# Moving the per-window combine-weight rows of the expert phase from the Vector engine to GpSimd

A Trainium2 kernel in raw Bass, reviewed for correctness before it was run.

## The reference

~~~python
import jax, jax.numpy as jnp
from jax import lax
import numpy as np
D_MODEL = 1024
BATCH = 1
SEQ = 256
DEPTH = 1
CHUNK = 64
Q_BLOCK = 128
EPS = 1e-6
CONV_WIDTH = D_MODEL
CONV_K = 3
N_HEADS = D_MODEL // 128
QK_NOPE = 128
QK_ROPE = 64
QK_HEAD = QK_NOPE + QK_ROPE
V_HEAD = D_MODEL // N_HEADS
Q_LORA = (3 * D_MODEL) // 8
KV_LORA = D_MODEL // 4
ROPE_BASE = 10000.0
COL_SIZES = (CONV_WIDTH, CONV_WIDTH, CONV_WIDTH, Q_LORA, KV_LORA, QK_ROPE, D_MODEL, D_MODEL)
D_IN_ALL = sum(COL_SIZES)
COL_SPLITS = tuple(int(v) for v in np.cumsum(COL_SIZES)[:-1])
N_GROUPS = 4
EXPERTS_PER_GROUP = 8
N_EXPERTS = N_GROUPS * EXPERTS_PER_GROUP
TOP_K = 2
D_EXPERT = D_MODEL // 4
kernel_name = 'hybrid_conv_mla_hmoe_block'
def rms_norm(x, g):
    xf = x.astype(jnp.float32)
    y = xf * lax.rsqrt(jnp.mean(xf * xf, axis=-1, keepdims=True) + EPS)
    return (y * g.astype(jnp.float32)).astype(x.dtype)
def rope_tables(positions):
    inv = ROPE_BASE ** (-jnp.arange(0, QK_ROPE, 2, dtype=jnp.float32) / QK_ROPE)
    ang = positions.astype(jnp.float32)[..., None] * inv
    return jnp.cos(ang)[:, :, None, :], jnp.sin(ang)[:, :, None, :]
def apply_rope(x, cos, sin):
    xf = x.astype(jnp.float32)
    x1, x2 = xf[..., :QK_ROPE // 2], xf[..., QK_ROPE // 2:]
    out = jnp.concatenate([x1 * cos - x2 * sin, x2 * cos + x1 * sin], axis=-1)
    return out.astype(x.dtype)
def short_causal_conv(u, w):
    S = u.shape[1]
    up = jnp.pad(u, ((0, 0), (CONV_K - 1, 0), (0, 0)))
    y = up[:, 0:S] * w[0]
    for k in range(1, CONV_K):
        y = y + up[:, k:k + S] * w[k]
    return y
def chunk_causal_attention(q, k, v):
    S = q.shape[1]
    scale = QK_HEAD ** -0.5
    outs = []
    for i in range(S // Q_BLOCK):
        q0 = i * Q_BLOCK
        kend = q0 + Q_BLOCK
        qb = q[:, q0:kend]
        kb = k[:, :kend]
        vb = v[:, :kend]
        s = jnp.einsum('bqhd,bkhd->bhqk', qb, kb).astype(jnp.float32) * scale
        q_chunk = (q0 + jnp.arange(Q_BLOCK)) // CHUNK
        k_chunk = jnp.arange(kend) // CHUNK
        mask = k_chunk[None, :] <= q_chunk[:, None]
        s = jnp.where(mask, s, jnp.finfo(jnp.float32).min)
        p = jax.nn.softmax(s, axis=-1).astype(v.dtype)
        outs.append(jnp.einsum('bhqk,bkhd->bqhd', p, vb))
    return jnp.concatenate(outs, axis=1)
def mla_branch(q_lat, kv_lat, k_rope_raw, cos, sin, q_a_norm_g, w_q_b, kv_a_norm_g, w_kv_b, q_norm_g, k_norm_g):
    B, S = q_lat.shape[0], q_lat.shape[1]
    q = (rms_norm(q_lat, q_a_norm_g) @ w_q_b).reshape(B, S, N_HEADS, QK_HEAD)
    q = rms_norm(q, q_norm_g)
    q = jnp.concatenate([q[..., :QK_NOPE], apply_rope(q[..., QK_NOPE:], cos, sin)], axis=-1)
    kv = (rms_norm(kv_lat, kv_a_norm_g) @ w_kv_b).reshape(B, S, N_HEADS, QK_NOPE + V_HEAD)
    k_nope, v = kv[..., :QK_NOPE], kv[..., QK_NOPE:]
    k_rope = jnp.broadcast_to(k_rope_raw[:, :, None, :], (B, S, N_HEADS, QK_ROPE))
    k = rms_norm(jnp.concatenate([k_nope, k_rope], axis=-1), k_norm_g)
    k = jnp.concatenate([k[..., :QK_NOPE], apply_rope(k[..., QK_NOPE:], cos, sin)], axis=-1)
    o = chunk_causal_attention(q, k, v)
    return o.reshape(B, S, N_HEADS * V_HEAD)
def hierarchical_moe(h, w_rg, b_rg, w_re, b_re, w_gate, w_up, w_down):
    B, S = h.shape[0], h.shape[1]
    g_logits = (h @ w_rg).astype(jnp.float32) + b_rg.astype(jnp.float32)
    g_prob = jax.nn.softmax(g_logits, axis=-1)
    g_onehot = jax.nn.one_hot(jnp.argmax(g_logits, axis=-1), N_GROUPS, dtype=jnp.float32)
    p_group = jnp.sum(g_prob * g_onehot, axis=-1)
    e_logits = ((h @ w_re).astype(jnp.float32) + b_re.astype(jnp.float32)).reshape(B, S, N_GROUPS, EXPERTS_PER_GROUP)
    e_sel = jnp.sum(e_logits * g_onehot[..., None], axis=-2)
    e_prob = jax.nn.softmax(e_sel, axis=-1)
    top_v, top_i = lax.top_k(e_prob, TOP_K)
    top_v = top_v / jnp.sum(top_v, axis=-1, keepdims=True)
    w_local = jnp.sum(jax.nn.one_hot(top_i, EXPERTS_PER_GROUP, dtype=jnp.float32) * top_v[..., None], axis=-2)
    comb = (g_onehot[..., :, None] * w_local[..., None, :] * p_group[..., None, None]).astype(h.dtype)
    out = jnp.zeros_like(h)
    for g in range(N_GROUPS):
        a = jax.nn.silu(jnp.einsum('bsd,edf->bsef', h, w_gate[g])) * jnp.einsum('bsd,edf->bsef', h, w_up[g])
        a = a * comb[:, :, g, :, None]
        out = out + jnp.einsum('bsef,efd->bsd', a, w_down[g])
    return out
def setup_inputs(seed: int = 0) -> dict:
    key = jax.random.key(seed)
    ks = jax.random.split(key, 24)
    f32 = jnp.float32
    nrm = lambda k, shape, s: jax.random.normal(k, shape, f32) * s
    L = DEPTH
    x = jax.random.normal(ks[0], (BATCH, SEQ, D_MODEL), f32)
    c = jax.random.normal(ks[1], (BATCH, D_MODEL), f32)
    offsets = jax.random.randint(ks[2], (BATCH, 1), 0, 4096, dtype=jnp.int32)
    positions = (offsets + jnp.arange(SEQ, dtype=jnp.int32)[None, :]).astype(jnp.int32)
    return {
        'x': x,
        'c': c,
        'positions': positions,
        'w_ada': nrm(ks[3], (L, D_MODEL, 6 * D_MODEL), D_MODEL ** -0.5),
        'b_ada': nrm(ks[4], (L, 6 * D_MODEL), 0.01),
        'norm1_g': 1.0 + nrm(ks[5], (L, D_MODEL), 0.02),
        'w_in': nrm(ks[6], (L, D_MODEL, D_IN_ALL), D_MODEL ** -0.5),
        'conv_w': nrm(ks[7], (L, CONV_K, CONV_WIDTH), CONV_K ** -0.5),
        'q_a_norm_g': 1.0 + nrm(ks[8], (L, Q_LORA), 0.02),
        'w_q_b': nrm(ks[9], (L, Q_LORA, N_HEADS * QK_HEAD), Q_LORA ** -0.5),
        'kv_a_norm_g': 1.0 + nrm(ks[10], (L, KV_LORA), 0.02),
        'w_kv_b': nrm(ks[11], (L, KV_LORA, N_HEADS * (QK_NOPE + V_HEAD)), KV_LORA ** -0.5),
        'q_norm_g': 1.0 + nrm(ks[12], (L, QK_HEAD), 0.02),
        'k_norm_g': 1.0 + nrm(ks[13], (L, QK_HEAD), 0.02),
        'w_o': nrm(ks[14], (L, D_MODEL, D_MODEL), D_MODEL ** -0.5),
        'norm2_g': 1.0 + nrm(ks[15], (L, D_MODEL), 0.02),
        'w_router_group': nrm(ks[16], (L, D_MODEL, N_GROUPS), D_MODEL ** -0.5),
        'b_router_group': nrm(ks[17], (L, N_GROUPS), 0.01),
        'w_router_expert': nrm(ks[18], (L, D_MODEL, N_EXPERTS), D_MODEL ** -0.5),
        'b_router_expert': nrm(ks[19], (L, N_EXPERTS), 0.01),
        'w_exp_gate': nrm(ks[20], (L, N_GROUPS, EXPERTS_PER_GROUP, D_MODEL, D_EXPERT), D_MODEL ** -0.5),
        'w_exp_up': nrm(ks[21], (L, N_GROUPS, EXPERTS_PER_GROUP, D_MODEL, D_EXPERT), D_MODEL ** -0.5),
        'w_exp_down': nrm(ks[22], (L, N_GROUPS, EXPERTS_PER_GROUP, D_EXPERT, D_MODEL), D_EXPERT ** -0.5),
    }
def reference(x, c, positions, w_ada, b_ada, norm1_g, w_in, conv_w, q_a_norm_g, w_q_b, kv_a_norm_g, w_kv_b,
              q_norm_g, k_norm_g, w_o, norm2_g, w_router_group, b_router_group, w_router_expert, b_router_expert,
              w_exp_gate, w_exp_up, w_exp_down):
    cos, sin = rope_tables(positions)
    c_act = jax.nn.silu(c)
    for l in range(DEPTH):
        mod = (c_act @ w_ada[l] + b_ada[l])[:, None, :]
        shift1, scale1, gate1, shift2, scale2, gate2 = jnp.split(mod, 6, axis=-1)
        h = rms_norm(x, norm1_g[l]) * (1.0 + scale1) + shift1
        z = h @ w_in[l]
        zx, zb, zc, q_lat, kv_lat, k_rope_raw, zg_conv, zg_mla = jnp.split(z, COL_SPLITS, axis=-1)
        y_conv = zb * short_causal_conv(zc * zx, conv_w[l])
        y_mla = mla_branch(q_lat, kv_lat, k_rope_raw, cos, sin, q_a_norm_g[l], w_q_b[l], kv_a_norm_g[l],
                           w_kv_b[l], q_norm_g[l], k_norm_g[l])
        merged = jax.nn.sigmoid(zg_conv) * y_conv + jax.nn.sigmoid(zg_mla) * y_mla
        x = x + gate1 * (merged @ w_o[l])
        h2 = rms_norm(x, norm2_g[l]) * (1.0 + scale2) + shift2
        y_moe = hierarchical_moe(h2, w_router_group[l], b_router_group[l], w_router_expert[l], b_router_expert[l],
                                 w_exp_gate[l], w_exp_up[l], w_exp_down[l])
        x = x + gate2 * y_moe
    return x
_drawn_inputs = setup_inputs
def setup_inputs(seed=0):
    import zlib
    import numpy as np
    out = dict(_drawn_inputs(seed))
    spreads = {}
    factors = {'q_a_norm_g': 8.0,
     'kv_a_norm_g': 8.0,
     'q_norm_g': 8.0,
     'k_norm_g': 8.0,
     'b_router_group': 24.895,
     'b_router_expert': 19.973,
     'norm2_g': 4.406}
    for name, (base, spread) in spreads.items():
        noise = np.random.default_rng([zlib.crc32(name.encode()), seed]).standard_normal(out[name].shape)
        drawn = base * np.exp(spread * noise) if base else spread * noise
        out[name] = __import__('jax').numpy.asarray(drawn.astype(out[name].dtype))
    for name, factor in factors.items():
        out[name] = (out[name] * factor).astype(out[name].dtype)
    return out
~~~

## The kernel before

This version passed the check below.

Parts that the change does not touch are left out, as marked.

~~~python
from contextlib import ExitStack
import concourse.bass as bass
from concourse import mybir
F32 = mybir.dt.float32
I32 = mybir.dt.int32
ACT = mybir.ActivationFunctionType
ALU = mybir.AluOpType
AX_X = mybir.AxisListType.X
PI = 3.14159265358979
P = 128
D = 1024
T = 256
KT = D // P
TT = T // P
HEADS = 8
NOPE, ROPE = 128, 64
QK = NOPE + ROPE
QL, KVL = 384, 256
GROUPS, PER_GROUP = 4, 8
EXPERTS = GROUPS * PER_GROUP
FF = 256
SLOTS = 2 * T
WIN = 32
EPS = 1e-6
LOW = -1.0e30
CHUNK = 64
SMALL_WIDTHS = (("b_ada", 48), ("g1", KT), ("g2", KT), ("c", KT), ("g_qa", 3), ("g_kva", 2),
                ("gq_nope", 1), ("gk_nope", 1), ("gq_rope", 1), ("gk_rope", 1), ("conv", 3 * KT),
                ("b_router", 36), ("w_router", KT * 36))
CONST_WIDTHS = (("ident", P), ("before", P), ("swap", P), ("slot_no", WIN), ("lane_no", 1), ("mask", T),
# ... lines 31 to 37 left out
SMALL, N_SMALL = places(SMALL_WIDTHS)
CONST, N_CONST = places(CONST_WIDTHS)
ADA_ITEMS, ADA_TILES = 12, 4
ADA_COLS = KT * ADA_TILES * P
LAT_TILES = 5
LAT_COLS = KT * (LAT_TILES * P + ROPE)
CONV_COLS = KT * 5 * P
WQ_AT = CONV_COLS
WKV_AT = WQ_AT + 3 * QK
MIX_COLS = WKV_AT + 2 * 256
WO_COLS = KT * 4 * P
GU_COLS = 2 * KT * FF
DOWN_COLS = (FF // P) * D
EX_SLOTS = 6
OWN = 4
WINDOWS = EXPERTS + SLOTS // WIN
def block_kernel(nc, xT_d, pos_d, small_d, const_d, ada_d, lat_d, mix_d, wo_d, gu_d, down_d, out_d):
    with ExitStack() as ctx:
        def sb(name, shape, dt=F32):
            return ctx.enter_context(nc.sbuf_tensor(name, shape, dt))
        def sem(name):
            return ctx.enter_context(nc.semaphore(name))
        ps = ctx.enter_context(nc.psum_tensor("ps", [P, 8, 512], F32))
# ... lines 61 to 72 left out
        eps_1 = sb("eps_1", [P, 1])
        c_rep = sb("c_rep", [P, KT, WIN])
        mod = sb("mod", [P, 48])
        a12 = sb("a12", [P, 2, KT])
# ... lines 77 to 113 left out
        work_at[0] = 0
        sel = piece(TT * WIN).rearrange("p (t n) -> p t n", t=TT)
        sel_both = piece(4 * WIN).rearrange("p (c t n) -> p c t n", c=2, t=TT)
        rows_sb = piece(T)
        xw = piece(KT * WIN).rearrange("p (k n) -> p k n", k=KT)
        gu_sb = piece(P)
        silu_t = piece(2 * WIN)
        act_t = piece(2 * WIN)
        ycomb = piece(2 * T)
        y_sb, comb = ycomb[:, 0:T], ycomb[:, T:2 * T]
        slot_row = piece(2 * T)
        weight_row = piece(2 * T)
        comb_both = piece(2 * T)
        slot_now = piece(WIN)
        lane_now = piece(1)
        wins = piece(3 * EXPERTS)
        lg = piece(72).rearrange("p (t n) -> p t n", t=TT)
        r2s = piece(T)
# ... lines 132 to 136 left out
        slots = piece(64).rearrange("p (t n) -> p t n", t=TT)
        slot_oh = piece(128).rearrange("p (c t n) -> p c t n", c=2, t=TT)
        slot_tok = piece(4).rearrange("p (c t) -> p c t", c=2)
        cnt = piece(EXPERTS)
        table = sb("table", [1, EXPERTS + 1], I32)
        ada_beside = wex[:, OWN - 1, 0:ADA_COLS]
        ada_rows = wex[:, OWN - 1, GU_COLS:GU_COLS + P]
        def sm(name, i=0, n=None, parts=P):
            a, w = SMALL[name]
            return small[0:parts, a + i:a + i + (n or w)]
        def co(name, parts=P):
            a, w = CONST[name]
            return const[0:parts, a:a + w]
        ident, before = co("ident"), co("before")
        x_landed, small_landed, const_landed, pos_landed = sem("x_landed"), sem("small_landed"), sem("const_landed"), sem("pos_landed")
        mix_landed = [sem("mix_landed0"), sem("mix_landed1")]
        ada_landed = [sem(f"ada_landed{s}") for s in range(4)]
        ada_done = sem("ada_done")
        gu_landed = [sem(f"gu_landed{s}") for s in range(EX_SLOTS)]
        down_landed = [sem(f"down_landed{s}") for s in range(EX_SLOTS)]
        dve_step = sem("dve_step")
        setup_done = sem("setup_done")
        c_ready, xsq_ready, xss_ready, r1_ready = sem("c_ready"), sem("xsq_ready"), sem("xss_ready"), sem("r1_ready")
        h_ready = sem("h_ready")
        lat_ready, lat_sq_ready, lat_ss_ready, lat_rms_ready = sem("lat_ready"), sem("lat_sq_ready"), sem("lat_ss_ready"), sem("lat_rms_ready")
        angles_ready, trig_ready = sem("angles_ready"), sem("trig_ready")
        krope_ready, kswap_ready, lat_norm_ready = sem("krope_ready"), sem("kswap_ready"), sem("lat_norm_ready")
        qk_ready, qr_ready, v_ready = sem("qk_ready"), sem("qr_ready"), sem("v_ready")
        sq_ready, v_copied, qx_ready = sem("sq_ready"), sem("v_copied"), sem("qx_ready")
        kss_ready, qss_ready, swap_ready = sem("kss_ready"), sem("qss_ready"), sem("swap_ready")
        rk_sqrt, qs_sqrt, kq_ready = sem("rk_sqrt"), sem("qs_sqrt"), sem("kq_ready")
        zxc_ready, zx_copied, u_done = sem("zxc_ready"), sem("zx_copied"), sem("u_done")
        s_ready, max_ready, exp_done, p_ready = sem("s_ready"), sem("max_ready"), sem("exp_done"), sem("p_ready")
        zbg_ready, conv_gate_ready, y_done = sem("zbg_ready"), sem("conv_gate_ready"), sem("y_done")
        pT_ready, pT_copied = sem("pT_ready"), sem("pT_copied")
        zgm_ready, mla_gate_ready = sem("zgm_ready"), sem("mla_gate_ready")
        o_ready, merged_ready = sem("o_ready"), sem("merged_ready")
        wo_ready, x2_ready, x2sq_ready, x2ss_ready, r2_ready, h2_ready = (sem("wo_ready"), sem("x2_ready"), sem("x2sq_ready"), sem("x2ss_ready"), sem("r2_ready"), sem("h2_ready"))
        h2_scaled = sem("h2_scaled")
        lg_ready, h2r_ready, h2r_copied = sem("lg_ready"), sem("h2r_ready"), sem("h2r_copied")
        gdiff_ready, gexp_ready, ediff_ready, eexp_ready = sem("gdiff_ready"), sem("gexp_ready"), sem("ediff_ready"), sem("eexp_ready")
        onehot_ready, rank_ready, table_ready = sem("onehot_ready"), sem("rank_ready"), sem("table_ready")
        w_tok_ready, slot_tok_ready, spread_ready, spread_copied = sem("w_tok_ready"), sem("slot_tok_ready"), sem("spread_ready"), sem("spread_copied")
        y_cleared = sem("y_cleared")
        ada_copied, ada_turned = sem("ada_copied"), sem("ada_turned")
        mod_ready = sem("mod_ready")
        xw_ready, gu_ready, gu_copied, gu_turned = sem("xw_ready"), sem("gu_ready"), sem("gu_copied"), sem("gu_turned")
        silu_done, act_done, down_ready = sem("silu_done"), sem("act_done"), sem("down_ready")
        sel_pair, sel_ready, comb_pair, comb_ready = sem("sel_pair"), sem("sel_ready"), sem("comb_pair"), sem("comb_ready")
        rows_ready, rows_copied, rows_turned = sem("rows_ready"), sem("rows_copied"), sem("rows_turned")
        y_copied, combined = sem("y_copied"), sem("combined")
        out_done, out_stored = sem("out_done"), sem("out_stored")
        MIX0 = 1
        WO0 = MIX0 + HEADS
        block = ctx.enter_context(nc.Block())
        def windows_before(eng, e):
            return eng.value_load(table[0:1, bass.ds(e, 1)], min_val=0, max_val=WINDOWS)
        @block.sync
        def _(sp):
            sp.dma_start(small[:], small_d).then_inc(small_landed, 16)
            def ada_load(n):
                sp.dma_start(wex[:, n, 0:ADA_COLS], ada_d[n]).then_inc(ada_landed[n], 16)
            def expert_load(s):
                sp.dma_start(ex_place[s][:, 0:GU_COLS], gu_d[s]).then_inc(gu_landed[s], 16)
                sp.dma_start(ex_place[s][:, GU_COLS:], down_d[s]).then_inc(down_landed[s], 16)
            def ring(n, dst_cols, src):
                before_it = n - 2
                if before_it == 0:
                    sp.wait_ge(lat_ready, 1)
                elif before_it >= MIX0:
                    sp.wait_ge(zgm_ready, before_it - MIX0 + 1)
                sp.dma_start(wmix[:, n % 2, 0:dst_cols], src).then_inc(mix_landed[n % 2], 16)
            ada_load(0)
            sp.dma_start(xT[:], xT_d).then_inc(x_landed, 16)
            sp.dma_start(const[:], const_d).then_inc(const_landed, 16)
            sp.dma_start(posi, pos_d).then_inc(pos_landed, 16)
            for n in range(1, 4):
                ada_load(n)
            ring(0, LAT_COLS, lat_d)
            for j in range(HEADS):
                ring(MIX0 + j, MIX_COLS, mix_d[j])
                sp.wait_ge(ada_done, 4 + j)
                sp.dma_start(ada_beside, ada_d[4 + j]).then_inc(ada_landed[3], 16)
                if 1 <= j < OWN:
                    expert_load(j - 1)
            for n in range(2):
                ring(WO0 + n, WO_COLS, wo_d[n])
            sp.wait_ge(ada_turned, 1 + HEADS)
            expert_load(OWN - 1)
            for n in range(2):
                sp.wait_ge(wo_ready, n + 1)
                expert_load(OWN + n)
            sp.wait_ge(table_ready, 1)
            def next_expert(s, e):
                upto = windows_before(sp, e + 1)
                sp.wait_ge(gu_ready, upto)
                sp.dma_start(ex_place[s][:, 0:GU_COLS], gu_d[e + EX_SLOTS]).then_inc(gu_landed[s], 16)
                sp.wait_ge(down_ready, upto)
                sp.dma_start(ex_place[s][:, GU_COLS:], down_d[e + EX_SLOTS]).then_inc(down_landed[s], 16)
            for e in range(EXPERTS - EX_SLOTS):
                next_expert(e % EX_SLOTS, e)
            for m in range(KT):
                sp.wait_ge(out_done, m + 1)
                sp.dma_start(out_d[m], xT[:, m, :]).then_inc(out_stored, 16)
            sp.wait_ge(out_stored, 16 * KT)
        @block.scalar
        def _(act):
            act.wait_ge(small_landed, 16)
            nc.scalar.activation(c_rep[:], sm("c").unsqueeze(2).broadcast_to([P, KT, WIN]), ACT.Silu).then_inc(c_ready, 1)
            act.wait_ge(x_landed, 16)
            nc.scalar.activation(merged, xT[:], ACT.Square).then_inc(xsq_ready, 1)
            act.wait_ge(angles_ready, 1)
            nc.scalar.activation(sin_t[:], sin_t[:], ACT.Sin)
            nc.scalar.activation(cos_t[:], cos_t[:], ACT.Sin).then_inc(trig_ready, 1)
            act.wait_ge(xss_ready, 1)
            act.wait_ge(setup_done, 4)
            nc.scalar.activation(rms[:, 0:T], ps[:, 3, 0:T], ACT.Sqrt, bias=eps_1[:], scale=1.0 / D).then_inc(r1_ready, 1)
            act.wait_ge(ada_done, 4)
            nc.scalar.copy(act2[:, 8:10, :].rearrange("p a n -> p (a n)"), ps[:, 0, :]).then_inc(ada_copied, 1)
            act.wait_ge(lat_ready, 1)
            nc.scalar.activation(merged[:, 0:2, :], ps[:, 1, :], ACT.Square)
            nc.scalar.activation(merged[:, 2:4, :], ps[:, 2, :], ACT.Square)
            nc.scalar.activation(merged[:, 4, :], ps[:, 4, 0:T], ACT.Square)
            nc.scalar.activation(k_rope_sq[:], ps[0:ROPE, 4, T:2 * T], ACT.Square).then_inc(lat_sq_ready, 1)
            act.wait_ge(lat_ss_ready, 1)
            nc.scalar.activation(rms[:, 0:T], ps[:, 3, 0:T], ACT.Sqrt, bias=eps_1[:], scale=1.0 / QL)
            nc.scalar.activation(rms[:, T:2 * T], ps[:, 3, T:2 * T], ACT.Sqrt, bias=eps_1[:], scale=1.0 / KVL).then_inc(lat_rms_ready, 1)
            with act.Fori(0, HEADS // 2) as i:
                for half in range(2):
                    n = i * 2 + (half + 1)
                    act.wait_ge(qk_ready, n)
                    nc.scalar.activation(q_sq, ps[:, 0, 0:T], ACT.Square)
                    nc.scalar.activation(k_sq, ps[:, 0, T:2 * T], ACT.Square)
                    act.wait_ge(qr_ready, n)
                    nc.scalar.activation(qr_sq, ps[0:ROPE, 1, 0:T], ACT.Square).then_inc(sq_ready, 1)
                    act.wait_ge(v_ready, n)
                    nc.scalar.copy(v_sb, ps[:, 2, 0:2 * P].rearrange("p (a b) -> p a b", a=2)).then_inc(v_copied, 1)
                    act.wait_ge(kss_ready, n)
                    nc.scalar.activation(rk_s, ps[:, 3, 0:T], ACT.Sqrt, bias=eps_1[:], scale=1.0 / QK).then_inc(rk_sqrt, 1)
                    act.wait_ge(qss_ready, n)
                    nc.scalar.activation(stat[:, 0:2], ps[:, 4, 0:2], ACT.Sqrt, bias=eps_q[:], scale=1.0).then_inc(qs_sqrt, 1)
                    act.wait_ge(zxc_ready, n)
                    nc.scalar.copy(zx, ps[:, 5, 0:T]).then_inc(zx_copied, 1)
                    act.wait_ge(max_ready, n + 1)
                    nc.scalar.activation(probs[:, 0:P], scores[:, 0:P], ACT.Exp, bias=stat[:, 6:7], scale=stat[:, 2:3], accum_out=stat[:, 8:9])
                    nc.scalar.activation(probs[:, P:P + T], scores[:, P:P + T], ACT.Exp, bias=stat[:, 7:8], scale=stat[:, 3:4], accum_out=stat[:, 9:10]).then_inc(exp_done, 1)
                    act.wait_ge(ada_done, n + 4)
                    nc.scalar.copy(ada_rows, ps[:, 0, 0:P]).then_inc(ada_copied, 1)
                    act.wait_ge(zbg_ready, n)
                    nc.scalar.activation(t_gate, ps[:, 6, T:2 * T], ACT.Tanh, scale=0.5).then_inc(conv_gate_ready, 1)
                    act.wait_ge(pT_ready, n)
                    nc.scalar.copy(pT, ps[:, 4, 0:P + T]).then_inc(pT_copied, 1)
                    act.wait_ge(zgm_ready, n)
                    nc.scalar.activation(m_gate, ps[:, 7, 0:T], ACT.Tanh, scale=0.5).then_inc(mla_gate_ready, 1)
# ... lines 291 to 306 left out
            act.wait_ge(spread_ready, 1)
            nc.scalar.copy(weight_row, ps[:, 2, :]).then_inc(spread_copied, 1)
            act.wait_ge(spread_ready, 2)
            nc.scalar.copy(slot_row, ps[:, 1, :]).then_inc(spread_copied, 1)
            act.wait_ge(y_cleared, 1)
            act.sem_inc(y_copied, 1)
            act.wait_ge(table_ready, 1)
            with act.Fori(0, windows_before(act, EXPERTS)) as n:
                act.wait_ge(gu_turned, n + 1)
                nc.scalar.activation(silu_t, ps[:, 1, 0:2 * WIN], ACT.Silu).then_inc(silu_done, 1)
                act.wait_ge(combined, n + 1)
                act.wait_ge(down_ready, n + 1)
                nc.scalar.copy(y_sb, ps[:, 2, 0:T]).then_inc(y_copied, 1)
        @block.tensor
        def _(pe):
            def mm(out, lhsT, rhs, start, stop, **kw):
                return nc.tensor.matmul(out, lhsT, rhs, start=start, stop=stop, **kw)
            def ada_item(items, out):
                w = items.rearrange("p (k c) -> p k c", k=KT)
                for k in range(KT):
                    for q in range(4):
                        last = mm(out[q * WIN:(q + 1) * WIN, :], c_rep[:, k, :], w[:, k, q * P:(q + 1) * P], k == 0, k == KT - 1)
                return last
            pe.wait_ge(c_ready, 1)
# ... lines 331 to 340 left out
            pe.wait_ge(const_landed, 16)
            rows = act2[:, 8:10, :].rearrange("p a n -> p (a n)")
            for a in range(4):
                last = nc.tensor.transpose(ps[:, 1, a * P:(a + 1) * P], rows[:, a * P:(a + 1) * P], ident)
            last.then_inc(ada_turned, 1)
            pe.wait_ge(mix_landed[0], 16)
# ... lines 347 to 364 left out
            pe.wait_ge(lat_norm_ready, 1)
            with pe.Fori(0, HEADS // 2) as i:
                for half in range(2):
                    done = i * 2 + half
# ... lines 369 to 471 left out
            def gather(n):
                pe.wait_ge(sel_ready, n + 1)
                for t in range(TT):
                    for q in range(4):
                        last = mm(ps[q * WIN:(q + 1) * WIN, 3, 0:T], sel[:, t, :], h2_rows[:, t, q * T:(q + 1) * T], t == 0, t == TT - 1)
                last.then_inc(rows_ready, 1)
            def turn_rows(n):
# ... lines 479 to 481 left out
            def combine(n):
                pe.wait_ge(y_copied, n + 1)
                pe.wait_ge(comb_ready, n + 1)
                for h in range(2):
                    for q in range(4):
                        last = mm(ps[:, 4 + q, h * T:(h + 1) * T], y_sb[q * WIN:(q + 1) * WIN, h * P:(h + 1) * P], comb[q * WIN:(q + 1) * WIN, :],
                                  False, True, skip_group_check=True)
                last.then_inc(combined, 1)
            def window(place, use, n):
                wgu = ex_place[place][:, 0:GU_COLS].rearrange("p (k c) -> p k c", k=KT)
# ... lines 492 to 494 left out
                for k in range(KT):
                    for q in range(4):
                        last = mm(ps[q * WIN:(q + 1) * WIN, 0, 0:P], xw[:, k, :], wgu[:, k, q * P:(q + 1) * P], k == 0, k == KT - 1)
                last.then_inc(gu_ready, 1)
                gather(n + 1)
# ... lines 500 to 505 left out
                for f in range(2):
                    for q in range(4):
                        last = mm(ps[q * WIN:(q + 1) * WIN, 2, 0:T], act_t[:, f * WIN:(f + 1) * WIN], wdn[:, f, q * T:(q + 1) * T], f == 0, f == 1)
                last.then_inc(down_ready, 1)
            gather(0)
            turn_rows(0)
            pe.wait_ge(spread_copied, 2)
            pe.wait_ge(table_ready, 1)
            upto = 0
            for e in range(EXPERTS):
                at, upto = upto, windows_before(pe, e + 1)
                with pe.Fori(at, upto) as n:
                    window(e % EX_SLOTS, 16 * (e // EX_SLOTS + 1), n)
            combine(upto)
        @block.vector
        def _(dve):
            v = nc.vector
            chain = [0, None]
            def step_value(k):
                return k if chain[1] is None else chain[1] + k
            def link(ins):
                chain[0] += 1
# ... lines 528 to 536 left out
            MAGIC = 1.5 * 2.0 ** 23
            dve.wait_ge(pos_landed, 16)
            dve.wait_ge(const_landed, 16)
            link(v.tensor_copy(posf, posi))
            link(v.tensor_scalar(posf, posf, co("inv_freq", ROPE), None, ALU.mult))
            for out, quarter in ((sin_t, 0.0), (cos_t, 0.25)):
                link(v.tensor_scalar(out[:], posf, 1.0 / (2 * PI), quarter, ALU.mult, ALU.add))
                link(v.tensor_scalar(out[:], out[:], MAGIC, None, ALU.add))
                link(v.tensor_scalar(out[:], out[:], MAGIC, None, ALU.subtract))
                link(v.scalar_tensor_tensor(rope_t, out[:], -C1, posf, ALU.mult, ALU.add))
                link(v.scalar_tensor_tensor(rope_t, out[:], -C2, rope_t, ALU.mult, ALU.add))
                link(v.scalar_tensor_tensor(rope_t, out[:], -C3, rope_t, ALU.mult, ALU.add))
                link(v.tensor_scalar(rope_t, rope_t, 2 * PI * quarter, None, ALU.add))
                last = v.tensor_scalar(out[:], rope_t, 3.141592, -3.141592, ALU.min, ALU.max)
                if quarter:
# ... lines 552 to 559 left out
            dve.wait_ge(ada_turned, 1)
            link(v.tensor_tensor(mod[:, 0:16], ps[:, 1, :].rearrange("p (a c) -> p a c", c=WIN)[:, :, 0:1].rearrange("p a c -> p (a c)"), sm("b_ada", 0, 16), ALU.add))
            link(v.scalar_tensor_tensor(a12[:, 0, :], mod[:, 8:16], 1.0, sm("g1"), ALU.add, ALU.mult))
            for k in range(KT):
                v.tensor_scalar(hT[:, k, :], hT[:, k, :], a12[:, 0, k:k + 1], mod[:, k:k + 1], ALU.mult, ALU.add).then_inc(h_ready, 1)
            dve.wait_ge(lat_sq_ready, 1)
            v.tensor_scalar(k_r, ps[0:ROPE, 4, T:2 * T], sm("gk_rope", parts=ROPE), None, ALU.mult).then_inc(krope_ready, 1)
            dve.wait_ge(lat_rms_ready, 1)
            link(v.reciprocal(rms, rms))
# ... lines 569 to 579 left out
            for read_out in (mod_ready, kq_ready, merged_ready, u_done, max_ready, y_done):
                dve.sem_inc(read_out, 1)
            base, STEPS = chain[0], 14
            with dve.Fori(0, HEADS // 2) as i:
                for half in range(2):
                    n = i * 2 + (half + 1)
# ... lines 586 to 588 left out
                    if half == 0:
                        dve.wait_ge(lat_norm_ready, 1)
                    v.tensor_scalar(q_x, ps[0:ROPE, 1, 0:T], sm("gq_rope", parts=ROPE), None, ALU.mult).then_inc(qx_ready, 1)
                    link(v.tensor_scalar(q_n, ps[:, 0, 0:T], stat[:, 15:16], None, ALU.mult))
                    dve.wait_ge(rk_sqrt, n)
                    link(v.reciprocal(rk, rk_s))
# ... lines 595 to 604 left out
                    c0 = SMALL["conv"][0]
                    link(v.tensor_scalar(conv_t, u[:, 0:T], small[:, bass.ds(j + c0, 1)], None, ALU.mult))
                    link(v.scalar_tensor_tensor(conv_t, u[:, 1:T + 1], small[:, bass.ds(j + (c0 + KT), 1)], conv_t, ALU.mult, ALU.add))
                    link(v.scalar_tensor_tensor(conv_t, u[:, 2:T + 2], small[:, bass.ds(j + (c0 + 2 * KT), 1)], conv_t, ALU.mult, ALU.add))
# ... lines 609 to 618 left out
                    link(v.reciprocal(stat[:, 10:12], stat[:, 8:10]))
                    link(v.tensor_scalar(probs[:, 0:P], probs[:, 0:P], stat[:, 10:11], None, ALU.mult))
                    v.tensor_scalar(probs[:, P:P + T], probs[:, P:P + T], stat[:, 11:12], None, ALU.mult).then_inc(p_ready, 1)
                    dve.wait_ge(conv_gate_ready, n)
                    link(v.scalar_tensor_tensor(y_conv, ps[:, 6, 0:T], 0.5, conv_t, ALU.mult, ALU.mult))
                    v.scalar_tensor_tensor(y_conv, t_gate, 1.0, y_conv, ALU.add, ALU.mult).then_inc(y_done, 1)
                    dve.wait_ge(ada_turned, n + 1)
                    v.tensor_tensor(mod[:, bass.ds(i * 8 + (half * 4 + 16), 4)], ps[:, 0, P:2 * P].rearrange("p (a c) -> p a c", c=WIN)[:, :, 0:1].rearrange("p a c -> p (a c)"),
                                    small[:, bass.ds(i * 8 + (half * 4 + 16 + SMALL["b_ada"][0]), 4)], ALU.add).then_inc(mod_ready, 1)
                    dve.wait_ge(mla_gate_ready, n)
# ... lines 629 to 633 left out
                    assert used == STEPS, used
            chain[0], chain[1] = base + HEADS * STEPS, None
            v.memset(ycomb, 0.0).then_inc(y_cleared, 1)
            dve.wait_ge(mod_ready, HEADS + 1)
# ... lines 638 to 652 left out
            G = [P, TT, GROUPS]
            E = [P, TT, PER_GROUP]
# ... lines 655 to 657 left out
            def first_of_max(values, number, top, tmp, onehot, shape, idx):
                link(v.tensor_reduce(top, values, AX_X, ALU.max))
                link(v.tensor_tensor(tmp, values, b(top, shape), ALU.is_equal))
                link(v.tensor_tensor(tmp, tmp, number, ALU.mult))
                link(v.tensor_reduce(idx, tmp, AX_X, ALU.min))
                link(v.tensor_tensor(onehot, number, b(idx, shape), ALU.is_equal))
            g_no = co("group_no").unsqueeze(1).broadcast_to(G)
            e_no = co("expert_no").unsqueeze(1).broadcast_to(E)
            lg_g = lg[:, :, 0:GROUPS]
            first_of_max(lg_g, g_no, s_work[:, 0, :], g_work[:, 0], g_work[:, 2], G, s_work[:, 1, :])
            v.tensor_tensor(g_work[:, 1], lg_g, b(s_work[:, 0, :], G), ALU.subtract).then_inc(gdiff_ready, 1)
            for t in range(TT):
                link(v.tensor_tensor(oh[:, 3, t, :].rearrange("p (g e) -> p g e", g=GROUPS),
                                     lg[:, t, GROUPS:].rearrange("p (g e) -> p g e", g=GROUPS),
                                     g_work[:, 2, t, :].unsqueeze(2).broadcast_to(G4), ALU.mult))
                link(v.tensor_reduce(e_work[:, 0, t, :], oh[:, 3, t, :].rearrange("p (g e) -> p e g", g=GROUPS), AX_X, ALU.add))
            first_of_max(e_work[:, 0], e_no, s_work[:, 2, :], e_work[:, 1], e_work[:, 2], E, s_work[:, 3, :])
            link(v.scalar_tensor_tensor(e_work[:, 3].rearrange("p t n -> p (t n)"), e_work[:, 2].rearrange("p t n -> p (t n)"), LOW,
                                        e_work[:, 0].rearrange("p t n -> p (t n)"), ALU.mult, ALU.add))
            first_of_max(e_work[:, 3], e_no, s_work[:, 4, :], e_work[:, 1], e_work[:, 4], E, s_work[:, 3, :])
            v.tensor_tensor(s_work[:, 5, :], s_work[:, 4, :], s_work[:, 2, :], ALU.subtract).then_inc(ediff_ready, 1)
            for c, e in ((0, 2), (1, 4)):
                for t in range(TT):
                    link(v.tensor_tensor(oh[:, c, t, :].rearrange("p (g e) -> p g e", g=GROUPS),
                                         g_work[:, 2, t, :].unsqueeze(2).broadcast_to(G4),
                                         e_work[:, e, t, :].unsqueeze(1).broadcast_to(G4), ALU.mult))
            v.tensor_tensor(oh[:, 2], oh[:, 0], oh[:, 1], ALU.add).then_inc(onehot_ready, 1)
            dve.wait_ge(gexp_ready, 1)
            link(v.tensor_reduce(s_work[:, 7, :], g_work[:, 1], AX_X, ALU.add))
            dve.wait_ge(eexp_ready, 1)
            link(v.scalar_tensor_tensor(s_work[:, 8, :], s_work[:, 6, :], 1.0, s_work[:, 7, :], ALU.add, ALU.mult))
            link(v.reciprocal(s_work[:, 8, :], s_work[:, 8, :]))
            v.tensor_tensor(s_work[:, 9, :], s_work[:, 8, :], s_work[:, 6, :], ALU.mult).then_inc(w_tok_ready, 1)
            v.tensor_copy(slot_now, co("slot_no"))
            link(v.tensor_copy(lane_now, co("lane_no")))
            dve.wait_ge(rank_ready, 1)
            E1 = EXPERTS
            windows, upto_e, first_slot = wins[:, 0:E1], wins[:, E1:2 * E1], wins[:, 2 * E1:3 * E1]
            link(v.tensor_scalar(windows, ps[:, 0, 64:96], 1.0, 1.0 / WIN, ALU.max, ALU.mult))
            link(v.tensor_scalar(windows, windows, 0.5 - 0.5 / WIN, MAGIC, ALU.add, ALU.add))
            link(v.tensor_scalar(windows, windows, MAGIC, None, ALU.subtract))
            link(v.tensor_tensor_scan(upto_e, ones[:, 0:E1], windows, 0.0, ALU.mult, ALU.add))
            link(v.tensor_tensor(first_slot, upto_e, windows, ALU.subtract))
            link(v.scalar_tensor_tensor(slots, first_slot.unsqueeze(1).broadcast_to([P, TT, E1]), float(WIN), ps[:, 0, 0:64].rearrange("p (t n) -> p t n", t=TT), ALU.mult, ALU.add))
            link(v.tensor_tensor(slot_oh, oh[:, 0:2], slots.unsqueeze(1).broadcast_to([P, 2, TT, E1]), ALU.mult))
            link(v.tensor_reduce(slot_tok, slot_oh, AX_X, ALU.add))
            dve.sem_inc(slot_tok_ready, 1)
            def select(n):
                v.tensor_tensor(sel_both, slot_now.unsqueeze(1).unsqueeze(1).broadcast_to([P, 2, TT, WIN]), slot_tok.unsqueeze(3).broadcast_to([P, 2, TT, WIN]),
                                ALU.is_equal).then_inc(sel_pair, 1)
                dve.wait_ge(sel_pair, n * 2 + 1)
                v.tensor_tensor(sel, sel_both[:, 0], sel_both[:, 1], ALU.add).then_inc(sel_ready, 1)
                v.tensor_scalar(slot_now, slot_now, float(WIN), None, ALU.add).then_inc(sel_pair, 1)
            def combine_rows(n):
                v.scalar_tensor_tensor(comb_both, slot_row, lane_now, weight_row, ALU.is_equal, ALU.mult).then_inc(comb_pair, 1)
                dve.wait_ge(comb_pair, n * 2 + 1)
                v.tensor_scalar(lane_now, lane_now, float(WIN), None, ALU.add).then_inc(comb_pair, 1)
                v.tensor_tensor(comb, comb_both[:, 0:T], comb_both[:, T:2 * T], ALU.add).then_inc(comb_ready, 1)
            select(0)
            v.memset(table[0:1, 0:1], 0.0)
            link(v.tensor_copy(table[0:1, 1:E1 + 1], upto_e[0:1, :]))
            dve.sem_inc(table_ready, 1)
            dve.sem_inc(comb_ready, 1)
            dve.wait_ge(sel_pair, 2)
            xw_ps = ps[:, 0, P:3 * P].rearrange("p (h q n) -> p q h n", h=2, q=4)
            xw_v = xw.rearrange("p (q h) n -> p q h n", h=2)
            dve.wait_ge(rows_ready, 1)
            v.tensor_copy(rows_sb, ps[:, 3, 0:T]).then_inc(rows_copied, 1)
            select(1)
            dve.wait_ge(rows_turned, 1)
            v.tensor_copy(xw_v, xw_ps).then_inc(xw_ready, 1)
            dve.wait_ge(spread_copied, 2)
            with dve.Fori(0, windows_before(dve, EXPERTS)) as n:
                dve.wait_ge(gu_ready, n + 1)
                v.tensor_copy(gu_sb, ps[:, 0, 0:P]).then_inc(gu_copied, 1)
                dve.wait_ge(rows_ready, n + 2)
                v.tensor_copy(rows_sb, ps[:, 3, 0:T]).then_inc(rows_copied, 1)
                dve.wait_ge(silu_done, n + 1)
                v.tensor_tensor(act_t, silu_t, ps[:, 1, 2 * WIN:4 * WIN], ALU.mult).then_inc(act_done, 1)
                dve.wait_ge(rows_turned, n + 2)
                v.tensor_copy(xw_v, xw_ps).then_inc(xw_ready, 1)
                dve.wait_ge(sel_pair, n * 2 + 4)
                select(n + 2)
                dve.wait_ge(combined, n + 1)
                dve.wait_ge(comb_pair, n * 2)
                combine_rows(n)
            dve.wait_ge(combined, windows_before(dve, EXPERTS) + 1)
            for m in range(KT):
                v.scalar_tensor_tensor(xT[:, m, :], ps[:, 4 + m // 2, (m % 2) * T:(m % 2 + 1) * T], mod[:, 40 + m:41 + m], xT[:, m, :], ALU.mult, ALU.add).then_inc(out_done, 1)
def constants():
    import numpy as np
    c = np.zeros((P, N_CONST), np.float32)
    def put(name, a):
        at, w = CONST[name]
        c[0:a.shape[0], at:at + w] = a
    put("ident", np.eye(P, dtype=np.float32))
    r = np.arange(P)
    put("before", (r[:, None] < r[None, :]).astype(np.float32))
    swap = np.zeros((ROPE, ROPE), np.float32)
    h = ROPE // 2
    for m in range(h):
        swap[m + h, m] = -1.0
        swap[m, m + h] = 1.0
    put("swap", np.concatenate([swap, swap], axis=1))
    put("lane_no", (r % WIN).astype(np.float32)[:, None])
    put("slot_no", np.broadcast_to(np.arange(WIN, dtype=np.float32), (P, WIN)))
    mask = np.zeros((P, T), np.float32)
    mask[0:CHUNK, T - CHUNK:] = LOW
    put("mask", mask)
    put("group_no", np.broadcast_to(np.arange(GROUPS, dtype=np.float32) - 100, (P, GROUPS)))
    put("expert_no", np.broadcast_to(np.arange(PER_GROUP, dtype=np.float32) - 100, (P, PER_GROUP)))
    put("row_no", np.arange(P, dtype=np.float32)[:, None])
    inv = np.float32(10000.0) ** (-np.arange(0, ROPE, 2, dtype=np.float32) / np.float32(ROPE))
    put("inv_freq", np.concatenate([inv, inv]).astype(np.float32)[:, None])
    return c
def kernel(**inputs):
    import numpy as np
    import concourse.bacc as bacc
    from concourse.bass_utils import run_bass_kernel_spmd as run
    a = {k: np.asarray(v) for k, v in inputs.items()}
    def cols(x):
        return x.reshape(-1, P).T
    def tiles(w, m):
        return w.reshape(w.shape[0] // P, P, m, P).transpose(1, 2, 0, 3).reshape(P, -1)
    def kcols(w):
        return w.reshape(w.shape[0] // P, P, -1).transpose(1, 0, 2).reshape(P, -1)
    small = np.zeros((P, N_SMALL), np.float32)
    def put(name, x):
        at, w = SMALL[name]
        small[0:x.shape[0], at:at + w] = x
    put("b_ada", cols(a["b_ada"][0]))
    put("g1", cols(a["norm1_g"][0]))
    put("g2", cols(a["norm2_g"][0]))
    put("c", cols(a["c"][0]))
    put("g_qa", cols(a["q_a_norm_g"][0]))
    put("g_kva", cols(a["kv_a_norm_g"][0]))
    put("gq_nope", a["q_norm_g"][0, :NOPE, None])
    put("gk_nope", a["k_norm_g"][0, :NOPE, None])
    put("gq_rope", a["q_norm_g"][0, NOPE:, None])
    put("gk_rope", a["k_norm_g"][0, NOPE:, None])
    put("conv", a["conv_w"][0].reshape(3 * KT, P).T)
    put("b_router", np.broadcast_to(np.concatenate([a["b_router_group"][0], a["b_router_expert"][0]]), (P, 36)))
# ... lines 800 to 813 left out
    wo = np.stack([tiles(a["w_o"][0][:, n * 512:(n + 1) * 512], 4) for n in range(2)])
    gate = a["w_exp_gate"][0].reshape(EXPERTS, KT, P, FF)
    up = a["w_exp_up"][0].reshape(EXPERTS, KT, P, FF)
    gate_up = np.concatenate([gate, up], axis=3).transpose(0, 2, 1, 3).reshape(EXPERTS, P, -1)
    down = a["w_exp_down"][0].reshape(EXPERTS, FF // P, P, D).transpose(0, 2, 1, 3).reshape(EXPERTS, P, -1)
    arrays = {
        "xT": a["x"][0].T.reshape(KT, P, T).transpose(1, 0, 2),
# ... lines 821 to 832 left out
    aps = [nc.dram_tensor(k, v.shape, mybir.dt.from_np(v.dtype), kind="ExternalInput").ap() for k, v in arrays.items()]
    out = nc.dram_tensor("out_yT", (KT, P, T), F32, kind="ExternalOutput").ap()
# ... lines 835 to 839 left out
~~~

## The change

The change takes the building of `comb`, the matrix that returns each window's expert rows to their tokens with weights, off the Vector engine's loop. A new GpSimd block compares `slot_row` with `lane_now`, multiplies by `weight_row`, advances `lane_now` and adds the two choices, once per window. The Vector loop then only evacuates PSUM and prepares the next selection. `comb_half` and `comb_pair` order the GpSimd steps, `comb_ready` orders TensorE's `combine` after them, and `combined` keeps `comb` from being rewritten before TensorE has read it.

~~~diff
--- before.py
+++ after.py
@@ -181,9 +181,9 @@
         ada_copied, ada_turned = sem("ada_copied"), sem("ada_turned")
         mod_ready = sem("mod_ready")
         xw_ready, gu_ready, gu_copied, gu_turned = sem("xw_ready"), sem("gu_ready"), sem("gu_copied"), sem("gu_turned")
         silu_done, act_done, down_ready = sem("silu_done"), sem("act_done"), sem("down_ready")
-        sel_pair, sel_ready, comb_pair, comb_ready = sem("sel_pair"), sem("sel_ready"), sem("comb_pair"), sem("comb_ready")
+        sel_pair, sel_ready, comb_half, comb_pair, comb_ready, pool_turn = (sem("sel_pair"), sem("sel_ready"), sem("comb_half"), sem("comb_pair"), sem("comb_ready"), sem("pool_turn"))
         rows_ready, rows_copied, rows_turned = sem("rows_ready"), sem("rows_copied"), sem("rows_turned")
         y_copied, combined = sem("y_copied"), sem("combined")
         out_done, out_stored = sem("out_done"), sem("out_stored")
         MIX0 = 1
@@ -238,8 +238,27 @@
             for m in range(KT):
                 sp.wait_ge(out_done, m + 1)
                 sp.dma_start(out_d[m], xT[:, m, :]).then_inc(out_stored, 16)
             sp.wait_ge(out_stored, 16 * KT)
+        @block.gpsimd
+        def _(pool):
+            pool.wait_ge(spread_copied, 2)
+            pool.sem_inc(comb_ready, 1)
+            pool.sem_inc(comb_pair, 1)
+            pool.wait_ge(table_ready, 1)
+            with pool.Fori(0, windows_before(pool, EXPERTS)) as n:
+                pool.wait_ge(comb_pair, n * 2 + 1)
+                pool.sem_inc(pool_turn, 1)
+                for c in range(2):
+                    rows = slice(c * T, (c + 1) * T)
+                    nc.gpsimd.tensor_scalar(comb_both[:, rows], slot_row[:, rows], lane_now, None, ALU.is_equal).then_inc(comb_half, 1)
+                pool.wait_ge(comb_half, n * 2 + 2)
+                pool.sem_inc(pool_turn, 1)
+                nc.gpsimd.tensor_scalar(lane_now, lane_now, float(WIN), None, ALU.add).then_inc(comb_pair, 1)
+                nc.gpsimd.tensor_tensor(comb_both, comb_both, weight_row, ALU.mult).then_inc(comb_pair, 1)
+                pool.wait_ge(comb_pair, n * 2 + 3)
+                pool.wait_ge(combined, n + 1)
+                nc.gpsimd.tensor_tensor(comb, comb_both[:, 0:T], comb_both[:, T:2 * T], ALU.add).then_inc(comb_ready, 1)
         @block.scalar
         def _(act):
             act.wait_ge(small_landed, 16)
             nc.scalar.activation(c_rep[:], sm("c").unsqueeze(2).broadcast_to([P, KT, WIN]), ACT.Silu).then_inc(c_ready, 1)
@@ -707,27 +726,20 @@
                                 ALU.is_equal).then_inc(sel_pair, 1)
                 dve.wait_ge(sel_pair, n * 2 + 1)
                 v.tensor_tensor(sel, sel_both[:, 0], sel_both[:, 1], ALU.add).then_inc(sel_ready, 1)
                 v.tensor_scalar(slot_now, slot_now, float(WIN), None, ALU.add).then_inc(sel_pair, 1)
-            def combine_rows(n):
-                v.scalar_tensor_tensor(comb_both, slot_row, lane_now, weight_row, ALU.is_equal, ALU.mult).then_inc(comb_pair, 1)
-                dve.wait_ge(comb_pair, n * 2 + 1)
-                v.tensor_scalar(lane_now, lane_now, float(WIN), None, ALU.add).then_inc(comb_pair, 1)
-                v.tensor_tensor(comb, comb_both[:, 0:T], comb_both[:, T:2 * T], ALU.add).then_inc(comb_ready, 1)
             select(0)
             v.memset(table[0:1, 0:1], 0.0)
             link(v.tensor_copy(table[0:1, 1:E1 + 1], upto_e[0:1, :]))
             dve.sem_inc(table_ready, 1)
-            dve.sem_inc(comb_ready, 1)
             dve.wait_ge(sel_pair, 2)
             xw_ps = ps[:, 0, P:3 * P].rearrange("p (h q n) -> p q h n", h=2, q=4)
             xw_v = xw.rearrange("p (q h) n -> p q h n", h=2)
             dve.wait_ge(rows_ready, 1)
             v.tensor_copy(rows_sb, ps[:, 3, 0:T]).then_inc(rows_copied, 1)
             select(1)
             dve.wait_ge(rows_turned, 1)
             v.tensor_copy(xw_v, xw_ps).then_inc(xw_ready, 1)
-            dve.wait_ge(spread_copied, 2)
             with dve.Fori(0, windows_before(dve, EXPERTS)) as n:
                 dve.wait_ge(gu_ready, n + 1)
                 v.tensor_copy(gu_sb, ps[:, 0, 0:P]).then_inc(gu_copied, 1)
                 dve.wait_ge(rows_ready, n + 2)
@@ -737,11 +749,8 @@
                 dve.wait_ge(rows_turned, n + 2)
                 v.tensor_copy(xw_v, xw_ps).then_inc(xw_ready, 1)
                 dve.wait_ge(sel_pair, n * 2 + 4)
                 select(n + 2)
-                dve.wait_ge(combined, n + 1)
-                dve.wait_ge(comb_pair, n * 2)
-                combine_rows(n)
             dve.wait_ge(combined, windows_before(dve, EXPERTS) + 1)
             for m in range(KT):
                 v.scalar_tensor_tensor(xT[:, m, :], ps[:, 4 + m // 2, (m % 2) * T:(m % 2 + 1) * T], mod[:, 40 + m:41 + m], xT[:, m, :], ALU.mult, ALU.add).then_inc(out_done, 1)
 def constants():
~~~

## The check

The check is the build for the chip, then a run in the instruction-level simulator with its race detector on. The run must end, and the outputs must be finite and agree with the reference within bounds. The ways it can end:

A. it passes
B. a data race: two accesses to the same memory (SBUF, PSUM or DRAM) that nothing orders, a PSUM bank conflict among them
C. a semaphore race: a wait that different increments can meet, or an increment or clear that is not ordered with a wait and can change what the wait sees
D. deadlock or hang: instructions wait on each other for ever, whether the build finds the cycle, the simulator stops, or the run times out
E. NaN or inf turns up in an output or on the way
F. wrong values: finite, but they differ from the reference by more than the check allows
G. a read of memory that was never written or still holds another tile's data, or an access out of bounds
H. the build refuses the kernel: no space, an operand or instruction that the hardware rules do not allow, or a check of the builder such as low-precision accumulation
I. the chip stops the program with an error

## The review, before the run

**Start of the GpSimd block.** `pool.wait_ge(spread_copied, 2)` covers both ScalarE copies, `weight_row` and `slot_row`. `lane_now` is initialised on the Vector engine by a linked copy. Vector issues `dve.sem_inc(table_ready, 1)` later in program order, and GpSimd waits for it before the loop. That same wait covers the `value_load` of `table`. The earlier phase's users of this arena are behind `spread_copied` and `table_ready` too, so the earlier first write of `comb_both` looks safe.

**`comb_pair` counts.** It starts at 1 through `pool.sem_inc(comb_pair, 1)`. Trip n waits for 2n+1 and adds two, one for the `lane_now` add and one for the multiply. It then waits for 2n+3, which needs both. For n=0 the values are 1, then 3; for n=1 they are 3, then 5. No partial set of increments meets a wait.

**`comb_half` counts.** There are two per trip and the wait is 2n+2, so both compares finish before `lane_now` is overwritten and before the multiply reads `comb_both`.

**`comb_ready` and `combined`.** The seed of 1 lets `combine(0)` run on the zeroed `ycomb`. GpSimd trip n waits for `combined` ≥ n+1 and then raises `comb_ready` to n+2, which `combine(n+1)` needs. With W windows the last value is W+1, matching `combine(upto)`. There is no cycle: `combine(n)` needs only trip n-1's row and ScalarE's trip n-1 copy.

**Zeroed `comb`.** The memset reaches TensorE through `y_cleared`, ScalarE's `act.sem_inc(y_copied, 1)` and `pe.wait_ge(y_copied, n + 1)`. GpSimd's first write follows `combined` ≥ 1, so it is ordered after both the memset and its read. Losing the Vector increment of `comb_ready` costs nothing.

**Waits removed from the Vector loop.**
- `gu_sb`, `rows_sb` and `xw` are rewritten only after `gu_ready`, `rows_ready` or `rows_turned` of a later TensorE step.
- `act_t` waits on `silu_done` n+1, which comes from TensorE work after the previous window's down matmuls.
- `sel` is rewritten after `rows_ready`; `sel_both` after `sel_pair` n*2+4.
- Reads of PSUM banks 0, 1 and 3 keep their own handshakes. None relied on `combined`.
- The final read of banks 4 to 7 keeps `combined` ≥ W+1.

**Least trusted place: reuse of `comb_both` across trips.** The add of trip n reads both halves, signals only `comb_ready`, and GpSimd never waits on that. Trip n+1 begins with `comb_pair` ≥ 2n+3, already met before that add is issued, and then writes `comb_both[:, rows]`. No semaphore orders this write after read; only GpSimd's program order does. The old code was stronger, because `combined` n+1 stood before the write.

Each partition is read and rewritten by the same Q7 core. The Trainium skill's "GPSIMD Engine Reference" warns about a Pool instruction reading partitions that a different core wrote in the preceding Pool instruction, and that is not the case here. The read is queued before the write on the same core, so the order holds unless the detector refuses same-engine program order for write after read. The write-after-write against the multiply is covered by `comb_pair`.

**`pool_turn`.** It is incremented twice a trip and never awaited. It gives each wait a sequencer instruction to land on ahead of a group of two operations, and cannot block anything.

**Operand rules.** All operands are fp32 in SBUF, which GpSimd can reach; `lane_now` is a `[P, 1]` scalar. Fused compare-and-multiply is split into `tensor_scalar` and `tensor_tensor`. Refusal of `is_equal` on this engine is a small risk.

**Numerics.** Compare to 0 or 1, multiply by the weight, then add gives the same values as the fused form. `lane_now` still advances by 32 after its use.

**Memory and bounds.** Tile shapes are unchanged, slices are 0:256 and 256:512 of a 512-wide piece, and only two semaphores are added.

Chances: A 64%, B 19%, C 4%, D 3%, E 0.5%, F 2%, G 1%, H 6%, I 0.5%.

Forecast: A

## The result

The version failed with a data race.

~~~text
RaceCondition: Single-core race (core 0)
WRITE(work) without proper synchronization with prior op READ(work) which is Pool instruction #10, but this WRITE is only synchronized with Pool instructions through #9.
Prior Instruction I-507 :  PL TensorTensor wait:S[combined]>=R[Pool_tmp_504] out=[dt.float32@work_set+1216:[[6850, 128], [1, 256]]] in=[dt.float32@work_set+2496:[[6850, 128], [1, 256]], dt.float32@work_set+2752:[[6850, 128], [1, 256]]] op=AluOpType.add  update:S[comb_ready]++1
Current Instruction I-493 :  PL TensorScalarPtr out=[dt.float32@work_set+2496:[[6850, 128], [1, 256]]] in=[dt.float32@work_set+1472:[[6850, 128], [1, 256]], dt.float32@work_set+3040:[[6850, 128], [1, 1]]] op0=AluOpType.is_equal reverse0=False op1=AluOpType.bypass reverse1=False apply_transpose=False is_tensor_scalar_addr=False is_scalar_tensor_tensor=False is_tensor_tensor_scan=False negate_second_output=False  update:S[comb_half]++1
~~~

## The repair

A later version passed the same check. Against the failing version:

~~~diff
--- before.py
+++ after.py
@@ -241,18 +241,19 @@
             sp.wait_ge(out_stored, 16 * KT)
         @block.gpsimd
         def _(pool):
             pool.wait_ge(spread_copied, 2)
             pool.sem_inc(comb_ready, 1)
             pool.sem_inc(comb_pair, 1)
             pool.wait_ge(table_ready, 1)
             with pool.Fori(0, windows_before(pool, EXPERTS)) as n:
                 pool.wait_ge(comb_pair, n * 2 + 1)
+                pool.wait_ge(comb_ready, n + 1)
                 pool.sem_inc(pool_turn, 1)
                 for c in range(2):
                     rows = slice(c * T, (c + 1) * T)
                     nc.gpsimd.tensor_scalar(comb_both[:, rows], slot_row[:, rows], lane_now, None, ALU.is_equal).then_inc(comb_half, 1)
                 pool.wait_ge(comb_half, n * 2 + 2)
                 pool.sem_inc(pool_turn, 1)
                 nc.gpsimd.tensor_scalar(lane_now, lane_now, float(WIN), None, ALU.add).then_inc(comb_pair, 1)
                 nc.gpsimd.tensor_tensor(comb_both, comb_both, weight_row, ALU.mult).then_inc(comb_pair, 1)
                 pool.wait_ge(comb_pair, n * 2 + 3)
~~~

## Why

**The place.** The tool names two Pool instructions on `work`. The read is I-507, an `add` from `work_set+2496` and `+2752` into `+1216`, raising `comb_ready`. That is the last line of the trip, `nc.gpsimd.tensor_tensor(comb, comb_both[:, 0:T], comb_both[:, T:2 * T], ALU.add).then_inc(comb_ready, 1)`.

The write is I-493, an `is_equal` into `+2496` that reads `+1472` and the scalar at `+3040`. The `piece` sizes identify these: `slot_row` at 1472 plus two rows of 512 puts `comb_both` at 2496. After that, 512 plus 32 puts `lane_now` at 3040. The write is therefore the first compare (c = 0), in a trip after the read.

**The order that is missing.** At the start of trip n the only hazard wait is `pool.wait_ge(comb_pair, n * 2 + 1)`.

- `comb_pair` is seeded to 1, and each trip adds two: one from the `lane_now` add and one from the multiply.
- After trip n-1's multiply it is therefore 2n+1. The wait is met without the final add, which raises `comb_ready` instead.
- Trip n-1 already reached the same value in its own `pool.wait_ge(comb_pair, n * 2 + 3)`, before the final add was issued.

No other wait stands between that add and the next compare, so only program order separates the read of `comb_both` from its overwrite. The numbers in the message fit: the read is #10 and synchronisation reaches #9. Among the Pool data operations the multiply stands just before the add, and it is the last whose completion `comb_pair` proves. The message does not say which kinds of instruction it numbers, so it does not fix the trip.

**Why the earlier version passed.** There the compare-and-multiply stood after `dve.wait_ge(combined, n + 1)`. `combined` n+1 comes from `combine(n)`, which had waited for `comb_ready` n+1, the completion of the previous trip's add. The read was ordered before the write through TensorE. The change put the compares and the multiply ahead of the `combined` wait and left only the add behind it, which cut that path.

**The repair.** The one added line is `pool.wait_ge(comb_ready, n + 1)`.

- `comb_ready` is raised only on GpSimd, by the seed of 1 and by one add per trip. Before trip n it reaches n+1 exactly when trip n-1's add has completed.
- Trip 0 passes on the seed.
- Both compares stand after the wait, so both halves of `comb_both` are covered. The later multiply, which also writes the buffer, follows them through `comb_half`.

This is a true ordering edge on the completion of the reader, not a way of hiding the access from the checker. It adds no cycle: it waits for an instruction earlier in the same queue, whose own wait on `combined` does not depend on the later trip. `comb_half` and `pool_turn` play no part in the fault; the repair leaves them and the Vector loop untouched.

The run stopped at its first race, so it shows nothing about what came later. The later version passing the same check shows that nothing else needed a change for this check.

## On a chip

Harm on a chip is not shown, and the code gives no clear path to it. The Trainium skill's "GPSIMD Engine Reference" says a Q7 core starts the next instruction once it has finished its share of the current one, and here each core reads and rewrites only its own partitions. The hazard that page reports as measured is a read across cores, so on this evidence the checker's objection is the certain one.

## The review in hindsight

The review found the exact pair: it named `comb_both` across trips, said "No semaphore orders this write after read; only GpSimd's program order does", and noted that the old wait on `combined` had been stronger. It still forecast A.

The step that went wrong is "The read is queued before the write on the same core, so the order holds unless the detector refuses same-engine program order for write after read." That answers for the hardware, while the check includes a race detector, and the clause after "unless" was left untested.

The code gave a hint. `pool.wait_ge(comb_half, n * 2 + 2)` stands between the compares that read `lane_now` and the Pool instruction that overwrites it, which is a write after read on one engine. The passing Vector version guarded the same hazard with `dve.wait_ge(comb_pair, n * 2 + 1)`. Both waits also order a read after write of `comb_both`, so they are no proof that program order is not accepted for a write after read; but the final add was the one reader in the GpSimd loop without such a wait. B deserved more weight.

The arithmetic on `comb_pair`, `comb_half`, `comb_ready` and `combined` was right, as was the remark that the multiply is covered, which fits the message's #9.

## What to carry to other kernels

When work moves to another engine and some instructions are hoisted above a wait, list every hazard that wait carried, including those it carried indirectly through a third engine. For each buffer reused in a loop, find the readers of the trip and check that each writer of the next trip waits, directly or through another engine, on those readers' completion, not just on a semaphore raised earlier in the trip. This race detector did not accept program order on GpSimd as ordering a write after a read, so such a hazard between two GpSimd instructions, found with no semaphore or drain behind it, should be counted as a race under such a check.
